# A change to a kernel

A Trainium2 kernel in raw Bass. Each change is traced through the code before it is run; then its result is given, and at the end why.

## The inputs

From the reference program:

~~~python
D_MODEL = 1024
BATCH = 1
SEQ = 512
DEPTH = 1
DEC_BATCH = 8
DEC_SEQ = 8
PAST_LEN = 256
PAGE_SIZE = 128
SSM_WIDTH = D_MODEL // 2
SSM_GROUP = 16
N_SSM_GROUPS = SSM_WIDTH // SSM_GROUP
SSM_STATE = 64
DT_MIN = 1e-3
DT_MAX = 1e-1
HEAD_DIM = 64
N_Q_HEADS = (D_MODEL // 2) // HEAD_DIM
N_KV_HEADS = 2
GQA = N_Q_HEADS // N_KV_HEADS
CMP_LEN = 32
CMP_STRIDE = 16
SLC_BLOCK = 64
TOP_N = 8
WINDOW = 512
Q_BLOCK = 128
NEG_INF = -1e30
FORCE_BONUS = 1e4
Q_W = N_Q_HEADS * HEAD_DIM
KV_W = 2 * N_KV_HEADS * HEAD_DIM
NSA_GATE_W = 3 * N_Q_HEADS
D_IN_PROJ = SSM_WIDTH + Q_W + 3 * KV_W + NSA_GATE_W + 2 * D_MODEL
N_EXPERT_GROUPS = 4
EXPERTS_PER_GROUP = 4
N_EXPERTS = N_EXPERT_GROUPS * EXPERTS_PER_GROUP
TOP_K_INNER = 2
D_FF_EXPERT = 256
MOE_CHUNK = 2048
PLE_DIM = 256
RMS_EPS = 1e-6
kernel_name = "hybrid_s5_nsa_hmoe_decode_step"
~~~

The reference program's inputs, by name, type and shape:

~~~text
x_prompt: float32 [1, 512, 1024]
x_sample: float32 [8, 8, 1024]
p_prompt: float32 [1, 1, 512, 256]
p_sample: float32 [1, 8, 8, 256]
cache_cmp_kv: float32 [1, 20, 128, 2, 2, 64]
cache_slc_kv: float32 [1, 20, 128, 2, 2, 64]
cache_win_kv: float32 [1, 8, 256, 2, 2, 64]
state_ssm: float32 [1, 8, 32, 64, 2]
page_table: int32 [8, 2]
norm1_g: float32 [1, 1024]
w_in: float32 [1, 1024, 3864]
ssm_lam_re: float32 [1, 32, 64]
ssm_lam_im: float32 [1, 32, 64]
ssm_log_dt: float32 [1, 32]
ssm_b_re: float32 [1, 32, 64, 16]
ssm_b_im: float32 [1, 32, 64, 16]
ssm_c_re: float32 [1, 32, 16, 64]
ssm_c_im: float32 [1, 32, 16, 64]
ssm_d: float32 [1, 512]
w_glu: float32 [1, 512, 512]
b_glu: float32 [1, 512]
cmp_pe: float32 [1, 2, 32, 64]
cmp_w1: float32 [1, 2, 32, 64, 64]
cmp_w2: float32 [1, 2, 64, 64]
w_ssm_out: float32 [1, 512, 1024]
w_nsa_out: float32 [1, 512, 1024]
w_o: float32 [1, 1024, 1024]
norm2_g: float32 [1, 1024]
w_route_group: float32 [1, 1024, 4]
b_route_group: float32 [1, 4]
w_route_expert: float32 [1, 1024, 16]
b_route_expert: float32 [1, 16]
w_exp_gate: float32 [1, 16, 1024, 256]
w_exp_up: float32 [1, 16, 1024, 256]
w_exp_down: float32 [1, 16, 256, 1024]
w_ple: float32 [1, 256, 1024]
w_ple_gate: float32 [1, 1024, 1024]
final_norm_g: float32 [1024]
~~~

## The kernel

This version passes the check below. Parts that the changes do not touch are left out, as marked.

~~~python
from contextlib import ExitStack
import math
import numpy as np
import concourse.bass as bass
from concourse import mybir
F32 = mybir.dt.float32
BF16 = mybir.dt.bfloat16
I32 = mybir.dt.int32
ALU = mybir.AluOpType
ACT = mybir.ActivationFunctionType
X = mybir.AxisListType.X
P = 128
D = 1024
KD = D // P
NP_, NSEQ, NDEC = 512, 8, 8
ROWS = NP_ + NSEQ * NDEC
# ... lines 17 to 20 left out
SSM_W, GRP, NG, NST = 512, 16, 32, 64
# ... lines 22 to 24 left out
NS = NG // 2
HD, NH, NKV, GQA = 64, 8, 2, 4
KVW = 256
COL_Q, COL_KV, COL_GA, COL_GB = 512, 1024, 1816, 2840
NKVG = 3 * KVW + 3 * NH
SCALE = HD ** -0.5
NEG = -1e30
CL, CS = 32, 16
# ... lines 33 to 35 left out
CJ_P = CT0 // CS
# ... lines 37 to 43 left out
RING = 6
GELU = ACT.Gelu_apprx_tanh
class Plan:
    def __init__(self):
        self.at, self.by, self.count, self.order = {}, {}, {}, []
    def add(self, key, engine):
        self.at[key] = len(self.order)
        self.order.append(key)
        self.count[engine] = self.count.get(engine, 0) + 1
        self.by[key] = (engine, self.count[engine])
    def done(self, key):
# ... lines 55 to 63 stand in the diff
ITEMS = attention_items()
GROUPS = []
for _i, _it in enumerate(ITEMS):
    if GROUPS and (ITEMS[GROUPS[-1][-1]][:3] == _it[:3]):
        GROUPS[-1].append(_i)
    else:
        GROUPS.append([_i])
# ... lines 71 to 89 stand in the diff
            steps.append(("turn", i - T_LAG))
        if 0 <= i - V_LAG < n:
            j = i - V_LAG
            steps.append(("value", j))
            if j == GROUPS[GROUP_OF[j]][-1]:
                steps.append(("gather", GROUP_OF[j]))
                if ITEMS[j][2] == 2:
                    late.append((i + O_LAG, GROUP_OF[j]))
# ... lines 98 to 103 stand in the diff
        for w in ("ga", "gb"):
            p.add((w, m, h), "act")
def gates_out(buf, n):
    return len(range(buf, n, 4))
def second_norm_steps():
    steps = []
# ... lines 110 to 119 left out
def embedding_steps():
    steps = [("product", NT - 1, 0), ("product", NT - 1, 1), ("turn", 0, 0)]
# ... lines 122 to 175 left out
    for what, i in attention_steps():
# ... lines 177 to 190 left out
    for what, t in second_norm_steps():
# ... lines 192 to 205 left out
    for what, t, c in embedding_steps():
# ... lines 207 to 214 left out
PLAN = make_plan()
# ... lines 216 to 222 left out
def build(nc, I, O):
# ... lines 224 to 234 left out
    with ExitStack() as ctx:
        def sem(name):
            return ctx.enter_context(nc.semaphore(name))
        def sb(name, shape, dt=F32, stack=ctx):
            return stack.enter_context(nc.sbuf_tensor(name, shape, dt))
        def flat(t):
            return (t if isinstance(t, bass.AP) else t[:]).rearrange("p a b -> p (a b)")
        ps = ctx.enter_context(nc.psum_tensor("ps", [P, 8, 512], F32))
        ident = sb("ident", [P, P])
        ident_b = sb("ident_b", [P, P], BF16)
        causal = sb("causal", [P, P], BF16)
# ... lines 246 to 258 left out
        hT = sb("hT", [P, KD, ROWS])
        gates = flat(hT).rearrange("p (m w n) -> p m w n", m=4, w=2)
        kv = sb("kv", [P, NT, NKVG])
        tgate = sb("tgate", [P, NT, 3 * NH])
        tgate_s = sb("tgate_s", [P, 4, 3])
        qg_t = sb("qg", [P, 2 * 4 * ROWS])
        qT = qg_t[:, 0:4 * ROWS].rearrange("p (g n) -> p g n", g=GQA)
# ... lines 266 to 304 left out
        with ExitStack() as late:
            onsaT = sb("onsaT", [P, 4, ROWS], stack=late)
            with ExitStack() as at:
                caches = sb("caches", [P, 2, NSEQ, 2, KVW], stack=at)
                kvct_t = sb("kvct", [P, 2 * CTOK], stack=at)
                kvct = kvct_t[:].rearrange("p (k n) -> p k n", k=2)
# ... lines 311 to 329 stand in the diff
                rs = sb("rs", [P, len(ITEMS)], stack=at)
                mx8 = sb("mx8", [P, NH], stack=at)
                rs8 = sb("rs8", [P, NH], stack=at)
                w8 = sb("w8", [P, 2, NH], stack=at)
                cm01 = sb("cm01", [P, 4, 32], stack=at)
                cmneg = sb("cmneg", [P, 4, 32], stack=at)
                csneg = sb("csneg", [P, 3, 32], stack=at)
# ... lines 337 to 343 stand in the diff
                mt = sb("mt", [P, 2, HALF], stack=fin_s)
                hn = sb("hn", [P, 2, D], stack=fin_s)
# ... lines 346 to 384 left out
        pe_done = sem("pe_done")
# ... lines 386 to 391 left out
        sq_done, rstd_done = sem("sum_squares"), sem("rstd_made")
# ... lines 393 to 399 stand in the diff
        gates_made, gd_out, gs_ld = sem("gates_made"), sem("gates_written"), sem("sample_gates_loaded")
        pt_ld = sem("page_table_loaded")
        w_cmp_zero, w2_ld, pe_ld, raw_ld = sem("w1_w2_zeroed"), sem("w2_loaded"), sem("embeddings_loaded"), [sem(f"raw_pages{i}") for i in range(NSEQ)]
        cache_ld = sem("caches_loaded")
# ... lines 404 to 410 stand in the diff
        lg_made, lg_exp = sem("logit_diffs"), sem("logit_exps")
# ... lines 412 to 427 left out
        def freed(key):
            last = PLAN.order[PLAN.at[key] - RING]
# ... lines 430 to 436 stand in the diff
            w_need[name] = (w_ld[i % NW], total[i % NW])
        def slot(name):
            return ring[W_AT[name] % NW]
        def wk(name, n, at=0, k=KD):
            return slot(name)[:, at:at + k * n].rearrange("p (k n) -> p k n", k=k)
# ... lines 442 to 445 left out
        def _(sp):
            xp = I["x_prompt"][0].rearrange("(t p) d -> p t d", p=P)
            xs = I["x_sample"].rearrange("s q d -> (s q) d")
            def rows(src, t, dst):
                a = src[0][:, t, :] if t < 4 else src[1]
                return sp.dma_start(dst[0:TILES[t], t, :], a)
            def load_weights(name):
# ... lines 453 to 456 left out
                def one(src, at, n, k=KD):
                    sp.dma_start(slot(name)[:, at:at + k * n].rearrange("p (k n) -> p k n", k=k),
                                 src.rearrange("(k p) n -> p k n", p=P)).then_inc(s, 16)
# ... lines 460 to 481 left out
                elif name[:3] == "w1k":
                    for h in range(NKV):
                        sp.dma_start(w1(int(name[3:]))[HD * h:HD * h + HD, :, HD * h:HD * h + HD],
                                     I["cmp_w1"][0][int(name[3:])].rearrange("i d e -> d i e")).then_inc(s, 16)
# ... lines 486 to 492 stand in the diff
                    one(w_in[:, COL_GB + at:COL_GB + at + 2 * P], 2048, 2 * P)
            for t in range(NT):
                rows((xp, xs), t, x_in).then_inc(x_ld[t], 16)
# ... lines 496 to 503 left out
            sp.wait_ge(*emptied(("kv", NT - 1, 1)))
            for n, (op, os) in enumerate(((o_cmp_p, o_cmp_s), (o_slc_p, o_slc_s), (o_win_p, None))):
                sp.dma_start(op[0, 0].rearrange("(t p) a h d -> p t (a h d)", p=P),
                             kv[:, 0:4, KVW * n:KVW * n + KVW]).then_inc(outs, 16)
                if os is not None:
                    sp.dma_start(os[0].rearrange("s q a h d -> (s q) (a h d)"),
                                 kv[0:64, 4, KVW * n:KVW * n + KVW]).then_inc(outs, 16)
# ... lines 511 to 572 left out
            load_weights("so")
            load_weights("no")
# ... lines 575 to 581 stand in the diff
                load_gates(m)
            sp.wait_ge(pe_done, PLAN.done(("o", len(GROUPS) - 1)))
            sp.wait_ge(*emptied(("o", len(GROUPS) - 1)))
            for t in range(NT):
                rows((xp, xs), t, x).then_inc(x_res, 16)
            sp.dma_start(w_rt[:, :, 0:4], I["w_route_group"][0].rearrange("(k p) n -> p k n", p=P)).then_inc(rt_ld, 16)
            sp.dma_start(w_rt[:, :, 4:20], I["w_route_expert"][0].rearrange("(k p) n -> p k n", p=P)).then_inc(rt_ld, 16)
            sp.dma_start(b_rt[:, 0:4], I["b_route_group"].broadcast_to([P, 4])).then_inc(rt_ld, 16)
            sp.dma_start(b_rt[:, 4:20], I["b_route_expert"].broadcast_to([P, 16])).then_inc(rt_ld, 16)
# ... lines 591 to 594 left out
            def load_gate_up(e, u):
                one = bass.ds(e, 1) if not isinstance(e, int) else slice(e, e + 1)
                sp.dma_start(wgu[:, u, :, :, :][:, 0], I["w_exp_gate"][0, one].rearrange("o (k p) n -> p (o k) n", p=P)).then_inc(gu_ld[u], 16)
                sp.dma_start(wgu[:, u, :, :, :][:, 1], I["w_exp_up"][0, one].rearrange("o (k p) n -> p (o k) n", p=P)).then_inc(gu_ld[u], 16)
            def load_down(e, u):
                one = bass.ds(e, 1) if not isinstance(e, int) else slice(e, e + 1)
# ... lines 601 to 635 left out
            for t in range(NT):
                sp.wait_ge(y_made, t + 1)
                dst = y_prompt[0][P * t:P * t + P, :] if t < 4 else ysm
# ... lines 639 to 641 left out
        def _(pool):
            count = [0]
            def link(ins):
                count[0] += 1
                ins.then_inc(pool_step, 1)
                pool.wait_ge(pool_step, count[0])
# ... lines 648 to 691 left out
            for n in range(NKV):
                lo, hi = HD * n, HD * (1 - n)
                for v in (w1(0), w1(1), w2):
                    pool.memset(v[lo:lo + HD, :, hi:hi + HD], 0.0).then_inc(w_cmp_zero, 1)
# ... lines 696 to 707 left out
            link(pool.iota(rowi[:, 0:1], [[0, 1]], base=0, channel_multiplier=1))
# ... lines 709 to 715 stand in the diff
                for par in range(2):
                    dstq = qpad[HD * k:HD * k + HD].rearrange("p (s two) n -> p s two n", two=2)[:, :, par,
# ... lines 718 to 723 stand in the diff
            pool.iota(row_f[:, 0], [[P, NT]], base=0, channel_multiplier=0, allow_small_or_imprecise_dtypes=True)
# ... lines 725 to 733 left out
            pool.wait_ge(pe_done, PLAN.done(("rt", NT - 1)))
            pool.wait_ge(*emptied(("first",)))
# ... lines 736 to 782 left out
        def _(pe):
# ... lines 784 to 787 left out
            def finish(ins):
                ins.then_inc(pe_done, 1)
            def product(out, pairs):
                for n, (a, b) in enumerate(pairs):
                    ins = pe.matmul(out, a, b, start=(n == 0), stop=(n == len(pairs) - 1))
                return ins
# ... lines 794 to 850 left out
            for i in range(8):
                o = begin(("k", i))
                for j in range(4):
                    s, lo = 4 * (i // 2) + j, 64 * (i % 2)
# ... lines 855 to 878 left out
            for i in range(8):
                o = begin(("y", i))
                for j in range(4):
                    s, lo = 4 * (i // 2) + j, 64 * (i % 2)
# ... lines 883 to 909 left out
            for i in range(10):
# ... lines 911 to 913 left out
                for u in range(2):
                    for k in range(2):
                        src = kv[:, 2 * i + u, P * k:P * k + P] if i < 2 else rawc[:, i - 2, u, P * k:P * k + P]
# ... lines 917 to 928 left out
            pe.wait_ge(w2_ld, 16 * NKV)
            pe.wait_ge(w_cmp_zero, 3 * NKV)
            for k in range(2):
                o = begin(("pre", k))
                pe.wait_ge(*w_need[f"w1k{k}"])
                finish(product(o[:, 0:NBLK], [(w1(k)[:, i], kvct[:, k, i:i + CS * (NBLK - 1) + 1:CS]) for i in range(CL)]))
            o = begin(("kc",))
# ... lines 936 to 944 stand in the diff
                if t < 3:
                    ins = pe.matmul(o[0:32, P * t:P * t + P], cx[:, 1, 1, j:j + 32], w2[:, 1], start=True, stop=True)
# ... lines 947 to 950 left out
            pe.wait_ge(consts, 2)
# ... lines 952 to 957 stand in the diff
                    o = begin(("kts", r, i))
                    pe.wait_ge(cache_ld, 16 * 17)
                    for j in range(4):
                        ins = pe.transpose(o[:, P * j:P * j + P], caches[:, r, 2 * i + j // 2, j % 2, 0:P], ident[:])
# ... lines 962 to 985 stand in the diff
                            pe.matmul(o[:, PAST:PAST + 64], qpad[:, 2 * b + u], kt[:, r - 1, NP_:ROWS], start=(u == 0), stop=False)
                        finish(pe.matmul(o[:, PAST:PAST + 64], ident_b[:], new_mask[:, b], start=False, stop=True))
                    else:
                        j = CJ_S + 2 * SJ * b
                        n = min(32, NBLK - j)
                        finish(product(o[:, 0:n], [(qpad[:, 2 * b + u], kc[:, j:j + n]) for u in range(2)]))
# ... lines 992 to 999 stand in the diff
                        at += n
                    finish(ins)
                elif what == "value":
                    g = GROUP_OF[i]
                    pe.wait_ge(*emptied(("t", i)))
                    if g >= 2 and i == GROUPS[g][0]:
                        pe.wait_ge(s_gath, g - 1)
# ... lines 1007 to 1019 stand in the diff
                    else:
                        ins = pe.matmul(o[:, 0:256].rearrange("p (a n) -> p a n", a=2), q[0:32, 0:P],
                                        vcs[0:32, b].unsqueeze(1).broadcast_to([32, 2, P]), start=True, stop=True)
# ... lines 1023 to 1036 stand in the diff
            for m in range(KD):
                for h in range(2):
# ... lines 1039 to 1043 left out
            pe.wait_ge(merged_made, 2 * KD)
# ... lines 1045 to 1168 left out
        def turn(eng, i, copy, take, empty):
            kind, b = ITEMS[i][0], ITEMS[i][1]
            o = take(("t", i))
            if i > V_LAG - T_LAG:
                eng.wait_ge(s_val, i - (V_LAG - T_LAG))
            q = pt[:, i % (V_LAG - T_LAG + 1)]
# ... lines 1175 to 1185 stand in the diff
                o = take(key + (k,))
# ... lines 1187 to 1193 left out
        def _(act):
            def col(ap, n):
                return ap.rearrange("(k p) -> p k", p=P)
            act.dma_start(g_cols[:, 0], col(I["norm1_g"][0], KD), allow_slow_non_contiguous=True).then_inc(gains_ld, 16)
            act.dma_start(g_cols[:, 1], col(I["norm2_g"][0], KD), allow_slow_non_contiguous=True).then_inc(gains_ld, 16)
            def take(key):
                act.wait_ge(pe_done, PLAN.done(key))
                return bank(key)
            def empty(ins):
                ins.then_inc(drained["act"], 1)
            def copy(key, dst, src):
                empty(act.activation(dst, src, ACT.Copy))
# ... lines 1206 to 1293 left out
            for m in range(4):
                for h in range(2):
                    o = take(("glu", m, h))
                    empty(act.activation(gluT[:, m, HALF * h:HALF * h + HALF], o[:, 0:HALF], ACT.Tanh,
                                         bias=stat[:, 3, m:m + 1], scale=0.5))
# ... lines 1299 to 1310 left out
            copy(None, kt[:, :, NP_:ROWS], o[:, 0:P].rearrange("p (r n) -> p r n", r=2))
# ... lines 1312 to 1318 stand in the diff
                    o = take(("s", i))
                    n = sum(item_keys(ITEMS[i]))
# ... lines 1321 to 1329 stand in the diff
                elif what == "cached":
# ... lines 1331 to 1334 left out
            for t in range(NT):
                p = TILES[t]
                act.wait_ge(*emptied(("wo", t, 1)))
                if t == 0:
                    act.wait_ge(pe_done, PLAN.done(("bb", KD - 1, 1)))
                act.activation(junk[0:p, 0:D], x[0:p, t], ACT.Square, accum_out=stat[0:p, 0, t:t + 1]).then_inc(sq_done, 1)
                act.wait_ge(sq_done, NT + t + 1)
            def take_product(t, c):
                if t >= 3:
                    act.wait_ge(pe_done, PLAN.done(("h2T", t, 1)))
# ... lines 1345 to 1413 left out
        def _(dve):
            count = [0]
            def link(ins):
                count[0] += 1
                ins.then_inc(dve_step, 1)
                dve.wait_ge(dve_step, count[0])
            def tt(out, a, b, op):
                return dve.tensor_tensor(out, a, b, op)
# ... lines 1422 to 1424 left out
            def empty(ins):
                ins.then_inc(drained["dve"], 1)
# ... lines 1427 to 1439 left out
            lr, li, dt, er, an, kk, ra, rb, mg, sn, cs, den, t0, t1, cr, ci, a1 = (sm[:, j] for j in range(17))
# ... lines 1441 to 1497 left out
            sc = [P, NS, GRP]
# ... lines 1499 to 1579 left out
            dve.wait_ge(masks, 1)
# ... lines 1581 to 1589 left out
            tt(new_mask[:], nmk[:, 1], nmk[:, 2], ALU.add).then_inc(row_masks, 1)
# ... lines 1591 to 1594 left out
            for k in range(2):
                o = take(("pre", k))
# ... lines 1597 to 1631 stand in the diff
                            dve.wait_ge(*emptied(("s", i - 3)))
# ... lines 1633 to 1635 left out
                        dve.tensor_reduce(nm[:, i:i + 1], sct[:, 0:32], axis=X, op=ALU.max, negate=True).then_inc(s_max, 1)
                elif what == "turn" and i % 2:
                    turn(dve, i, lambda d, s: dve.tensor_copy(d, s), take, empty)
                elif what == "gather":
                    g = i
                    last = GROUPS[g][-1]
                    kind, b, r, h = ITEMS[last]
# ... lines 1643 to 1695 stand in the diff
                    cut = slice(HALF * h, HALF * h + HALF)
# ... lines 1697 to 1868 left out
def kernel(**inputs):
# ... lines 1870 to 1872 left out
    arrays, ins, outs = {}, {}, []
# ... lines 1874 to 1876 left out
        ins[name] = nc.dram_tensor(f"in_{name}", a.shape, mybir.dt.from_np(a.dtype), kind="ExternalInput").ap()
    for i, shape in enumerate(_OUTS):
        outs.append(nc.dram_tensor(f"out_{i}", shape, F32, kind="ExternalOutput").ap())
# ... lines 1880 to 1882 left out
~~~

## The check

Each version is built for the chip and then run in the instruction-level simulator with its race detector on. The run must end, and the outputs must be finite and agree with the reference within bounds. A version can fail by a data race, a semaphore race, a deadlock, NaN or inf, wrong values, a read of memory that it has not written, or a refusal by the build. The simulator fills memory that was never written with NaN and refuses most reads of bytes that still belong to an earlier tile.

## Change 1, to the kernel above

~~~diff
--- before.py
+++ after.py
@@ -55,9 +55,6 @@
         return self.at[key] + 1
 def attention_items():
     items = []
-    for b in range(4):
-        items += [("c", b, 0, 0)]
-        items += [("p", b, r, h) for r in (1, 2) for h in range(NH)]
     for t in range(NSEQ // 2):
         items += [("sc", t, 0, 0), ("s", t, 1, 0), ("s", t, 2, 0)]
     return items
@@ -71,19 +68,11 @@
 GROUP_OF = {i: g for g, m in enumerate(GROUPS) for i in m}
 T_LAG, V_LAG, O_LAG = 3, 5, 2
 def item_keys(it):
-    kind, b = it[0], it[1]
-    if kind == "p":
-        return [128] * (b + 1)
-    if kind == "c":
-        return [128, 128]
-    return [32] if kind == "sc" else [128, 128, 64]
+    return [32] if it[0] == "sc" else [128, 128, 64]
 def attention_steps():
-    steps, late = [], []
+    steps, late = [("cached", i) for i in range(8)], []
     n = len(ITEMS)
-    first = [it[0] for it in ITEMS].index("sc")
     for i in range(n + V_LAG + O_LAG):
-        if 0 <= i - (first - 8) < 8:
-            steps.append(("cached", i - (first - 8)))
         if i < n:
             steps.append(("score", i))
         if 0 <= i - T_LAG < n:
@@ -98,6 +87,48 @@
         if late and late[0][0] == i:
             steps.append(("out", late.pop(0)[1]))
     return steps
+UNITS = [(b, r, half) for b in range(4) for r in (1, 2) for half in range(2)]
+U_LAG, PBUFS, PTS = 2, 3, 6
+def unit_chunks(u):
+    b, r, half = UNITS[u]
+    return (["c"] if r == 1 else []) + list(range(b + 1))
+def prompt_steps():
+    steps = []
+    for i in range(len(UNITS) + U_LAG):
+        if i < len(UNITS):
+            b, r, half = UNITS[i]
+            if (r, half) == (1, 0):
+                steps.append(("cs", b, 0))
+            steps.append(("s", i, 0))
+            if (r, half) == (1, 0):
+                steps.append(("cw", b, 0))
+        v = i - U_LAG
+        if v >= 0:
+            chunks = unit_chunks(v)
+            for k, c in enumerate(chunks):
+                steps.append(("t", v, c))
+                if k:
+                    steps.append(("v", v, chunks[k - 1]))
+            steps.append(("v", v, chunks[-1]))
+            if UNITS[v][1:] == (2, 1):
+                steps.append(("o", UNITS[v][0], 0))
+        if i < len(UNITS):
+            steps.append(("w", i, 0))
+    return steps
+PROMPT = prompt_steps()
+SLOT_OF, TURN_OF, TAKEN_BY = {}, {}, {}
+for _w, _i, _c in PROMPT:
+    if _w == "cs":
+        SLOT_OF["c", _i] = len(SLOT_OF)
+    elif _w == "s":
+        for _k in range(2):
+            SLOT_OF["s", _i, _k] = len(SLOT_OF)
+    elif _w == "t":
+        TURN_OF[_i, _c] = len(TURN_OF)
+        _e = "act" if _c == 3 else "dve"
+        TAKEN_BY[_i, _c] = (_e, 1 + sum(_x == _e for _x, _ in TAKEN_BY.values()))
+N_SLOTS, N_TURNS = len(SLOT_OF), len(TURN_OF)
+N_TAKEN = {e: sum(x == e for x, _ in TAKEN_BY.values()) for e in ("act", "dve")}
 KD_A = 3
 def gate_jobs(p, m):
     for h in range(2):
@@ -311,19 +342,24 @@
                 kts = kvct_t[:, 0:2 * NSEQ * PAST].rearrange("p (r s n) -> p r s n", r=2, s=NSEQ)
                 pe_r = flat(hT)[0:2 * CL, 4096:4096 + 2 * HD].rearrange("p (u d) -> p u d", u=2)
                 w2 = flat(hT)[:, 4224:4224 + 2 * P].rearrange("p (k e) -> p k e", k=2)
-                cxr = sb("cxr", [P, 4, 32], stack=at)
                 rawc = flat(hT)[:, 0:NSEQ * 2 * KVW].rearrange("p (s u n) -> p s u n", s=NSEQ, u=2)
                 cx = sb("cx", [P, 2, 2, NBLK], stack=at)
                 cc = sb("cc", [P, 2], stack=at)
                 kc = sb("kc", [P, NBLK], stack=at)
-                vcbd = sb("vcbd", [P, NKV, GQA, HD], stack=at)
+                kcbd = sb("kcbd", [P, NKV, 32], stack=at)
+                vcp = sb("vcp", [32, P], stack=at)
                 vcs = sb("vcs", [32, 4, P], stack=at)
                 kt = sb("kt", [P, 2, ROWS], stack=at)
                 qpad = sb("qpad", [P, NSEQ, P], stack=at)
-                pb = sb("pb", [P, T_LAG + 1, 512], stack=at)
-                pt = sb("pt", [P, V_LAG - T_LAG + 1, 512], stack=at)
-                ob = sb("ob", [P, 2, 512], stack=at)
-                tmp_o = sb("tmp_o", [P, 512], stack=at)
+                work = sb("work", [P, 10, 512], stack=at)
+                probs = [flat(hT)[:, 0:2048], flat(hT)[:, 2048:4096], flat(work[:, 0:4])]
+                ptp = work[:, 4:10]
+                pb, pt, ob, tmp_o = work[:, 0:4], work[:, 4:7], work[:, 7:9], work[:, 9]
+                pc = sb("pc", [P, 256], stack=at)
+                nm_p = sb("nm_p", [P, N_SLOTS, 2], stack=at)
+                rs_p = sb("rs_p", [P, N_SLOTS, 2], stack=at)
+                w_p = sb("w_p", [P, len(UNITS), 2, 2], stack=at)
+                w_c = sb("w_c", [P, NH], stack=at)
                 sct = sb("sct", [P, 256], stack=at)
                 osd = sb("osd", [P, 2, 2, HD], stack=at)
                 nm = sb("nm", [P, len(ITEMS)], stack=at)
@@ -337,7 +373,7 @@
                 sel4 = sb("sel4", [P, 4], stack=at)
                 rowi = sb("rowi", [P, 3], I32, stack=at)
                 rowf = sb("rowf", [P, 4], stack=at)
-                nmk = pb[:].rearrange("p i n -> p (i n)")[:, 0:3 * 4 * 64].rearrange("p (i j n) -> p i j n", i=3, j=4)
+                nmk = flat(work[:, 0:4])[:, 0:3 * 4 * 64].rearrange("p (i j n) -> p i j n", i=3, j=4)
             with ExitStack() as fin_s:
                 merged = sb("merged", [P, KD, ROWS], stack=fin_s)
                 x = sb("x", [P, NT, D], stack=fin_s)
@@ -393,7 +429,6 @@
         u_out, uc_ld, k_out, w_toep = sem("u_written"), sem("u_by_chunks"), [sem(f"taps_written{u}") for u in range(2)], sem("toeplitz_loaded")
         dt_done, angles, trig = sem("dt_made"), sem("angles_made"), sem("sin_cos_made")
         powers, v_made, g_made = sem("powers_made"), sem("v_made"), sem("g_made")
-        half_done = sem("first_kv_head_done")
         ucg_made = sem("u_by_groups")
         w_zero, ud_made, walked, y_gelu = sem("toeplitz_zeroed"), sem("skip_made"), sem("states_walked"), sem("y_activated")
         glu_made, fin_out, outs = sem("glu_made"), sem("states_written"), sem("outputs_written")
@@ -404,7 +439,11 @@
         cmp_g = sem("cmp_gelu")
         masks, row_masks, qpad_made = sem("masks_made"), sem("row_masks_made"), sem("qpad_made")
         bglu_half, si_made = sem("glu_bias_halved"), sem("silu_made")
-        s_max, s_prob, s_val, s_gath = sem("score_max"), sem("probabilities"), sem("values_done"), sem("values_taken")
+        s_max, s_val, s_gath = sem("score_max"), sem("values_done"), sem("values_taken")
+        pr_scores, pr_max, pr_exp, pr_wts = sem("prompt_scores"), sem("prompt_max"), sem("prompt_exp"), sem("prompt_weights")
+        pr_scaled, pc_ready, pr_turned, pr_values = sem("prompt_scaled"), sem("compressed_scaled"), sem("prompt_turned"), sem("prompt_values")
+        pr_took = {"dve": sem("prompt_taken_dve"), "act": sem("prompt_taken_act")}
+        pr_out, pr_taken = sem("prompt_out"), sem("prompt_out_taken")
         osd_made = sem("sample_outputs")
         merged_made = sem("merged_made")
         x_res, hn_made = sem("x_reloaded"), sem("hn_made")
@@ -430,7 +469,7 @@
             return drained[PLAN.by[last][0]], PLAN.by[last][1]
         def emptied(key):
             return drained[PLAN.by[key][0]], PLAN.by[key][1]
-        w_parts = {"g%d" % i: 2 for i in range(KD // 2)} | {"q": KD * NKV, "w1k0": NKV, "w1k1": NKV}
+        w_parts = {"g%d" % i: 2 for i in range(KD // 2)} | {"q": KD * NKV, "w1k0": NKV, "w1k1": NKV, "no": NKV}
         w_need, total = {}, [0] * NW
         for i, (name, _) in enumerate(WEIGHTS):
             total[i % NW] += 16 * w_parts.get(name, 1)
@@ -486,7 +525,9 @@
                 elif name == "so":
                     one(I["w_ssm_out"][0], 0, D, 4)
                 elif name == "no":
-                    one(I["w_nsa_out"][0], 0, D, 4)
+                    for h in range(NKV):
+                        sp.dma_start(wk("no", D, 0, 4)[HD * h:HD * h + HD],
+                                     I["w_nsa_out"][0].rearrange("(h m d) n -> h d m n", h=NKV, m=GQA)[h]).then_inc(s, 16)
                 else:
                     at = 2 * P * int(name[1:])
                     one(w_in[:, COL_GA + at:COL_GA + at + 2 * P], 0, 2 * P)
@@ -575,7 +616,7 @@
             load_weights("wo0")
             def load_gates(m):
                 sp.dma_start(gates[:, m % 4], tg_dram[m]).then_inc(tg_ld[m % 4], 16)
-            sp.wait_ge(pe_done, PLAN.done(("vcs",)))
+            sp.wait_ge(pr_turned, N_TURNS)
             for b in range(4):
                 sp.wait_ge(tg_out[b], 16 * gates_out(b, 2 * KD))
             for m in range(4):
@@ -709,7 +750,7 @@
             link(pool.iota(csneg[:, 0, :], [[1, 32]], base=0, channel_multiplier=0, allow_small_or_imprecise_dtypes=True))
             pool.iota(nmk[:, 0], [[-16, 4], [1, 64]], base=0, channel_multiplier=0,
                       allow_small_or_imprecise_dtypes=True).then_inc(masks, 1)
-            pool.memset(vcbd[:], 0.0).then_inc(masks, 1)
+            pool.memset(kcbd[:], 0.0).then_inc(masks, 1)
             link(pool.memset(qpad[:], 0.0))
             pool.wait_ge(*emptied(("q", 3, 1)))
             for k in range(NKV):
@@ -718,6 +759,13 @@
                                 64 * par + 32 * k:64 * par + 32 * k + 32].rearrange("p s (g q) -> p s g q", g=GQA)
                     srcq = qT[HD * k:HD * k + HD, :, NP_:ROWS].rearrange("p g (s two q) -> p s two g q", two=2, q=NDEC)[:, :, par]
                     pool.tensor_copy(dstq, srcq).then_inc(qpad_made, 1)
+            for what, i, _ in PROMPT:
+                if what == "w":
+                    n = P * (UNITS[i][0] + 1)
+                    p4 = probs[i % PBUFS][:, 0:4 * n].rearrange("p (h n) -> p h n", h=4)
+                    pool.wait_ge(pr_wts, i + 1)
+                    pool.tensor_tensor(p4, p4, w_p[:, i].rearrange("p a b -> p (a b)").unsqueeze(2).broadcast_to([P, 4, n]), ALU.mult
+                                       ).then_inc(pr_scaled, 1)
             pool.wait_ge(pe_done, PLAN.done(("o", len(GROUPS) - 1)))
             pool.wait_ge(*emptied(("o", len(GROUPS) - 1)))
             pool.iota(slot_no[:], [[1, P]], base=1, channel_multiplier=0, allow_small_or_imprecise_dtypes=True)
@@ -936,9 +984,8 @@
             pe.wait_ge(cmp_g, 1)
             finish(pe.matmul(o[:, 0:NBLK], w2[:, 0], cx[:, 0, 1], start=True, stop=True))
             o = begin(("vcp",))
-            pe.wait_ge(cmp_g, 3)
-            finish(pe.matmul(o[:, 0:P], cxr[:].rearrange("p g j -> p (g j)"), w2[:, 1],
-                             start=True, stop=True))
+            pe.wait_ge(cmp_g, 2)
+            finish(pe.matmul(o[0:32, 0:P], cx[:, 1, 1, CJ_P:CJ_P + 32], w2[:, 1], start=True, stop=True))
             o = begin(("vcs",))
             for t in range(4):
                 j = CJ_S + 2 * SJ * t
@@ -952,6 +999,75 @@
             pe.wait_ge(row_masks, 1)
             pe.wait_ge(qpad_made, 4)
             pe.wait_ge(*emptied(("vcs",)))
+            for what, i, c in PROMPT:
+                if what == "cs":
+                    at = SLOT_OF["c", i]
+                    if at >= 2:
+                        pe.wait_ge(pr_exp, at - 1)
+                    for m in range(GQA):
+                        ins = pe.matmul(ps[:, 2 * (at % 2), 64 * m:64 * m + 64], qT[:, m, P * i:P * i + P],
+                                        kcbd[:].rearrange("p k j -> p (k j)"), start=True, stop=True)
+                    ins.then_inc(pr_scores, 1)
+                elif what == "s":
+                    b, r, half = UNITS[i]
+                    n = P * (b + 1)
+                    for k in range(2):
+                        at = SLOT_OF["s", i, k]
+                        if at >= 2:
+                            pe.wait_ge(pr_exp, at - 1)
+                        for kh in range(NKV):
+                            pe.matmul(ps[:, 2 * (at % 2) + kh, n - P:n], ident_b[:], causal[:], start=True, stop=False,
+                                      skip_group_check=True)
+                    for k in range(2):
+                        at = SLOT_OF["s", i, k]
+                        for kh in range(NKV):
+                            lo = HD * kh
+                            ins = pe.matmul(ps[:, 2 * (at % 2) + kh, 0:n], qT[lo:lo + HD, 2 * half + k, P * b:P * b + P],
+                                            kt[lo:lo + HD, r - 1, 0:n], start=False, stop=True, skip_group_check=True)
+                        ins.then_inc(pr_scores, 1)
+                elif what == "t":
+                    at = TURN_OF[i, c]
+                    if at >= 2:
+                        last = [k for k in TURN_OF if TURN_OF[k] == at - 2][0]
+                        pe.wait_ge(pr_took[TAKEN_BY[last][0]], TAKEN_BY[last][1])
+                    b, r, half = UNITS[i]
+                    n = P * (b + 1)
+                    if c == "c":
+                        pe.wait_ge(pc_ready, b + 1)
+                    else:
+                        pe.wait_ge(pr_scaled, i + 1)
+                    for kh in range(NKV):
+                        for k in range(2):
+                            to = P * (2 * kh + k)
+                            if c == "c":
+                                src = 32 * (2 * (2 * half + k) + kh)
+                                ins = pe.transpose(ps[0:32, 4 + at % 2, to:to + P], pc[:, src:src + 32], ident[:])
+                            else:
+                                src = (2 * k + kh) * n + P * c
+                                ins = pe.transpose(ps[:, 4 + at % 2, to:to + P], probs[i % PBUFS][:, src:src + P], ident[:])
+                    ins.then_inc(pr_turned, 1)
+                elif what == "v":
+                    at = TURN_OF[i, c]
+                    pe.wait_ge(pr_took[TAKEN_BY[i, c][0]], TAKEN_BY[i, c][1])
+                    b, r, half = UNITS[i]
+                    first = (r, half) == (1, 0) and c == "c"
+                    if first and b >= 2:
+                        pe.wait_ge(pr_taken, b - 1)
+                    vcol = KVW * r + P
+                    rows = 32 if c == "c" else P
+                    for kh in range(NKV):
+                        lo = HD * kh
+                        v = vcp[0:32, lo:lo + HD] if c == "c" else kv[:, c, vcol + lo:vcol + lo + HD]
+                        ins = pe.matmul(ps[lo:lo + HD, 6 + b % 2, 256 * half:256 * half + 256], v,
+                                        ptp[0:rows, at % PTS, 256 * kh:256 * kh + 256], start=first, stop=(r == 2 and c == b),
+                                        skip_group_check=True)
+                    ins.then_inc(pr_values, 1)
+                elif what == "o":
+                    pe.sem_inc(pr_out, 1)
+            pe.wait_ge(pr_exp, N_SLOTS)
+            for eng in ("act", "dve"):
+                pe.wait_ge(pr_took[eng], N_TAKEN[eng])
+            pe.wait_ge(pr_taken, 4)
             for what, i in attention_steps():
                 if what == "cached":
                     r, i = i // 4, i % 4
@@ -962,24 +1078,9 @@
                     finish(ins)
                     continue
                 kind, b, r, h = ITEMS[i] if what in ("score", "turn", "value") else ITEMS[GROUPS[i][0]]
-                kh, m = h // GQA, h % GQA
-                lo = HD * kh
                 if what == "score":
                     o = begin(("s", i))
-                    if kind == "p":
-                        n = P * (b + 1)
-                        pe.matmul(o[:, 0:n], qT[lo:lo + HD, m, P * b:P * b + P], kt[lo:lo + HD, r - 1, 0:n], start=True, stop=False)
-                        finish(pe.matmul(o[:, n - P:n], ident_b[:], causal[:], start=False, stop=True))
-                    elif kind == "c":
-                        for hh in range(NH):
-                            if hh == GQA:
-                                ins.then_inc(half_done, 1)
-                                pe.wait_ge(half_done, b + 1)
-                            l = HD * (hh // GQA)
-                            ins = pe.matmul(o[:, 32 * hh:32 * hh + 32], qT[l:l + HD, hh % GQA, P * b:P * b + P],
-                                            kc[l:l + HD, CJ_P:CJ_P + 32], start=True, stop=True)
-                        finish(ins)
-                    elif kind == "s":
+                    if kind == "s":
                         pe.wait_ge(*emptied(("kts", 1, 3)))
                         product(o[:, 0:PAST], [(qpad[:, 2 * b + u], kts[:, r - 1, 2 * b + u]) for u in range(2)])
                         for u in range(2):
@@ -992,8 +1093,6 @@
                 elif what == "turn":
                     o = begin(("t", i))
                     pe.wait_ge(*emptied(("s", i)))
-                    if kind == "c":
-                        pe.wait_ge(s_prob, b + 1)
                     at = 0
                     for c, n in enumerate(item_keys(ITEMS[i])):
                         ins = pe.transpose(o[0:n, P * c:P * c + P], pb[:, i % (T_LAG + 1), at:at + n], ident[:])
@@ -1007,13 +1106,7 @@
                     o = ps[:, RING + g % 2, :]
                     vcol = KVW * r + P
                     q = pt[:, i % (V_LAG - T_LAG + 1)]
-                    if kind == "p":
-                        ins = product(o[:, HD * h:HD * h + HD],
-                                      [(q[:, P * c:P * c + P], kv[:, c, vcol + lo:vcol + lo + HD]) for c in range(b + 1)])
-                    elif kind == "c":
-                        for k in range(NKV):
-                            ins = pe.matmul(o[:, 256 * k:256 * k + 256], q[:, P * k:P * k + P], vcbd[:, k], start=True, stop=True)
-                    elif kind == "s":
+                    if kind == "s":
                         ins = product(o[:, 0:256].rearrange("p (a n) -> p a n", a=2),
                                       [(q[:, P * c:P * c + P], caches[:, r - 1, 2 * b:2 * b + 2, c, P:KVW]) for c in range(2)]
                                       + [(q[0:64, 256:384], kv[0:64, 4, vcol:vcol + P].unsqueeze(1).broadcast_to([64, 2, P]))])
@@ -1023,14 +1116,8 @@
                     ins.then_inc(s_val, 1)
                 elif what == "out":
                     o = begin(("o", i))
-                    if b < 4 and kind == "p":
-                        pe.wait_ge(s_gath, i + 1)
-                        pe.wait_ge(osd_made, b + 1)
-                        for k in range(4):
-                            ins = pe.transpose(o[:, P * k:P * k + P], ob[:, b % 2, P * k:P * k + P], ident[:])
-                    else:
-                        pe.wait_ge(osd_made, 4 + b + 1)
-                        ins = pe.transpose(o[:, 0:P], osd[:, b % 2], ident[:])
+                    pe.wait_ge(osd_made, b + 1)
+                    ins = pe.transpose(o[:, 0:P], osd[:, b % 2], ident[:])
                     finish(ins)
             pe.wait_ge(*emptied(("o", len(GROUPS) - 1)))
             pe.wait_ge(glu_made, 8)
@@ -1175,11 +1262,15 @@
             if kind == "s":
                 copy(q[:, 0:256], o[:, 0:256])
                 empty(copy(q[0:64, 256:384], o[0:64, 256:384]))
-            elif kind == "sc":
+            else:
                 empty(copy(q[0:32, 0:P], o[0:32, 0:P]))
-            else:
-                n = P * len(item_keys(ITEMS[i]))
-                empty(copy(q[:, 0:n], o[:, 0:n]))
+        def turned_probs(eng, i, c, copy):
+            at = TURN_OF[i, c]
+            rows = 32 if c == "c" else P
+            eng.wait_ge(pr_turned, at + 1)
+            if at >= PTS:
+                eng.wait_ge(pr_values, at - PTS + 1)
+            copy(ptp[0:rows, at % PTS], ps[0:rows, 4 + at % 2, :]).then_inc(pr_took[TAKEN_BY[i, c][0]], 1)
         def turned_norm(dve, t, key, which, take, empty):
             p = TILES[t]
             for k in range(2):
@@ -1312,7 +1403,25 @@
             for k in range(2):
                 act.wait_ge(*emptied(("pre", k)))
                 act.activation(cx[:, k, 1], cx[:, k, 0], GELU).then_inc(cmp_g, 1)
-            act.activation(cxr[:], cx[:, 1, 0, CJ_P:CJ_P + 32].unsqueeze(1).broadcast_to([P, 4, 32]), GELU).then_inc(cmp_g, 1)
+            for what, i, c in PROMPT:
+                if what == "cs":
+                    act.wait_ge(pr_max, SLOT_OF["c", i] + 1)
+                    if i:
+                        act.wait_ge(pr_turned, TURN_OF[4 * i - 3, "c"] + 1)
+                    act.activation(pc[:], sct[:], ACT.Exp).then_inc(pr_exp, 1)
+                elif what == "s":
+                    n = P * (UNITS[i][0] + 1)
+                    if i >= PBUFS:
+                        act.wait_ge(pr_turned, TURN_OF[i - PBUFS, unit_chunks(i - PBUFS)[-1]] + 1)
+                    for k in range(2):
+                        at = SLOT_OF["s", i, k]
+                        act.wait_ge(pr_max, at + 1)
+                        for kh in range(NKV):
+                            ins = act.activation(probs[i % PBUFS][:, (2 * k + kh) * n:(2 * k + kh) * n + n], ps[:, 2 * (at % 2) + kh, 0:n],
+                                                 ACT.Exp, bias=nm_p[:, at, kh:kh + 1], accum_out=rs_p[:, at, kh:kh + 1])
+                        ins.then_inc(pr_exp, 1)
+                elif what == "t" and TAKEN_BY[i, c][0] == "act":
+                    turned_probs(act, i, c, lambda d, v: act.activation(d, v, ACT.Copy))
             for what, i in attention_steps():
                 if what == "score":
                     kind = ITEMS[i][0]
@@ -1321,9 +1430,7 @@
                     if i > T_LAG:
                         act.wait_ge(pe_done, PLAN.done(("t", i - T_LAG - 1)))
                     act.wait_ge(s_max, i + 1)
-                    if kind == "c":
-                        empty(act.activation(pb[:, i % (T_LAG + 1), 0:n], sct[:, 0:n], ACT.Exp))
-                    elif kind == "sc":
+                    if kind == "sc":
                         empty(act.activation(pb[:, i % (T_LAG + 1), 0:n], sct[:, 0:n], ACT.Exp, bias=nm[:, i:i + 1], accum_out=rs[:, i:i + 1]))
                     else:
                         empty(act.activation(pb[:, i % (T_LAG + 1), 0:n], o[:, 0:n], ACT.Exp, bias=nm[:, i:i + 1], accum_out=rs[:, i:i + 1]))
@@ -1597,35 +1704,63 @@
                 link(dve.tensor_copy(cc[:, k:k + 1], o[:, 0:1]))
                 empty(dve.tensor_scalar(cx[:, k, 0], o[:, 0:NBLK], cc[:, k:k + 1], None, ALU.add))
             o = take(("kc",))
+            dve.wait_ge(masks, 2)
+            for k in range(NKV):
+                dve.tensor_copy(kcbd[HD * k:HD * k + HD, k], o[HD * k:HD * k + HD, CJ_P:CJ_P + 32])
             empty(dve.tensor_copy(kc[:], o[:, 0:NBLK]))
             o = take(("vcp",))
-            dve.wait_ge(masks, 2)
-            for g in range(4):
-                ins = dve.tensor_copy(vcbd[32 * g:32 * g + 32, :, g], o[32 * g:32 * g + 32, 0:P].rearrange("p (k n) -> p k n", k=NKV))
-            empty(ins)
+            empty(dve.tensor_copy(vcp[:], o[0:32, 0:P]))
             o = take(("vcs",))
             link(dve.memset(vcs[:], 0.0))
             dve.tensor_copy(vcs[:, 0:3], o[0:32, 0:3 * P].rearrange("p (t n) -> p t n", t=3))
             empty(dve.tensor_copy(vcs[0:31, 3], o[0:31, 3 * P:4 * P]))
             dve.wait_ge(gs_ld, 16 * 16)
             dve.wait_ge(gates_made, NT + 2)
+            h8 = [P, NH, 32]
+            sv = sct[:].rearrange("p (h j) -> p h j", h=NH)
+            pv = pc[:].rearrange("p (h j) -> p h j", h=NH)
+            def gates_of(b, r):
+                return tgate[:, b].rearrange("p (k m r) -> p r m k", k=NKV, m=GQA)[:, r]
+            for what, i, c in PROMPT:
+                if what == "cs":
+                    at = SLOT_OF["c", i]
+                    dve.wait_ge(pr_scores, at + 1)
+                    v = ps[:, 2 * (at % 2), 0:256].rearrange("p (h j) -> p h j", h=NH)
+                    link(tt(sv, v, cmneg[:, i:i + 1].broadcast_to(h8), ALU.add))
+                    link(dve.tensor_reduce(mx8[:], sv, axis=X, op=ALU.max))
+                    tt(sv, sv, mx8[:].unsqueeze(2).broadcast_to(h8), ALU.subtract).then_inc(pr_max, 1)
+                elif what == "s":
+                    n = P * (UNITS[i][0] + 1)
+                    for k in range(2):
+                        at = SLOT_OF["s", i, k]
+                        dve.wait_ge(pr_scores, at + 1)
+                        dve.tensor_reduce(nm_p[:, at], ps[:, 2 * (at % 2):2 * (at % 2) + 2, 0:n], axis=X, op=ALU.max, negate=True
+                                          ).then_inc(pr_max, 1)
+                elif what == "cw":
+                    dve.wait_ge(pr_exp, SLOT_OF["c", i] + 1)
+                    link(dve.tensor_reduce(rs8[:], pv, axis=X, op=ALU.add))
+                    link(tt(pv, pv, cm01[:, i:i + 1].broadcast_to(h8), ALU.mult))
+                    link(dve.reciprocal(w_c[:], rs8[:]))
+                    link(tt(w_c[:].rearrange("p (m k) -> p m k", k=NKV), w_c[:].rearrange("p (m k) -> p m k", k=NKV), gates_of(i, 0), ALU.mult))
+                    tt(pv, pv, w_c[:].unsqueeze(2).broadcast_to(h8), ALU.mult).then_inc(pc_ready, 1)
+                elif what == "w":
+                    b, r, half = UNITS[i]
+                    at = SLOT_OF["s", i, 0]
+                    dve.wait_ge(pr_exp, at + 2)
+                    link(dve.reciprocal(w_p[:, i], rs_p[:, at:at + 2]))
+                    tt(w_p[:, i], w_p[:, i], gates_of(b, r)[:, 2 * half:2 * half + 2], ALU.mult).then_inc(pr_wts, 1)
+                elif what == "t" and TAKEN_BY[i, c][0] == "dve":
+                    turned_probs(dve, i, c, lambda d, v: dve.tensor_copy(d, v))
+                elif what == "o":
+                    dve.wait_ge(pr_out, i + 1)
+                    dve.tensor_copy(onsaT[:, :, P * i:P * i + P], ps[:, 6 + i % 2].rearrange("p (m n) -> p m n", m=4)).then_inc(pr_taken, 1)
             for what, i in attention_steps():
                 if what == "score":
                     kind, b, r, h = ITEMS[i]
                     o = take(("s", i))
                     n = sum(item_keys(ITEMS[i]))
-                    if kind in "ps":
+                    if kind == "s":
                         dve.tensor_reduce(nm[:, i:i + 1], o[:, 0:n], axis=X, op=ALU.max, negate=True).then_inc(s_max, 1)
-                    elif kind == "c":
-                        v = o[:, 0:256].rearrange("p (h j) -> p h j", h=NH)
-                        sv = sct[:].rearrange("p (h j) -> p h j", h=NH)
-                        pv = pb[:, i % (T_LAG + 1), 0:256].rearrange("p (h j) -> p h j", h=NH)
-                        link(tt(sv, v, cmneg[:, b:b + 1].broadcast_to([P, NH, 32]), ALU.add))
-                        link(dve.tensor_reduce(mx8[:], sv, axis=X, op=ALU.max))
-                        tt(sv, sv, mx8[:].unsqueeze(2).broadcast_to([P, NH, 32]), ALU.subtract).then_inc(s_max, 1)
-                        dve.wait_ge(*emptied(("s", i)))
-                        link(dve.tensor_reduce(rs8[:], pv, axis=X, op=ALU.add))
-                        tt(pv, pv, cm01[:, b:b + 1].broadcast_to([P, NH, 32]), ALU.mult).then_inc(s_prob, 1)
                     else:
                         m = min(32, NBLK - (CJ_S + 2 * SJ * b))
                         if b:
@@ -1643,53 +1778,31 @@
                     o = ps[:, RING + g % 2, :]
                     dve.wait_ge(s_val, last + 1)
                     w = w8[:, g % 2]
-                    if kind in "cp":
-                        src = rs8[:] if kind == "c" else rs[:, GROUPS[g][0]:last + 1]
-                        link(dve.reciprocal(w, src))
-                        link(tt(w, w, tgate[:, b, r:3 * NH:3], ALU.mult))
-                        wb = w.unsqueeze(2).broadcast_to([P, NH, HD])
-                        ov = o.rearrange("p (h n) -> p h n", h=NH)
-                        dst = ob[:, b % 2] if r == 0 else tmp_o[:]
-                        if r == 0 and b >= 2:
-                            dve.wait_ge(*emptied(("o", GROUP_OF[ITEMS.index(("p", b - 2, 2, NH - 1))])))
-                        ins = tt(dst.rearrange("p (h n) -> p h n", h=NH), ov, wb, ALU.mult)
-                        ins.then_inc(s_gath, 1)
-                        dve.wait_ge(s_gath, g + 1)
-                        if r:
-                            ins = tt(ob[:, b % 2], ob[:, b % 2], tmp_o[:], ALU.add)
-                            if r == 2:
-                                ins.then_inc(osd_made, 1)
-                            else:
-                                link(ins)
-                    else:
-                        link(dve.reciprocal(w[:, 0:1], rs[:, last:last + 1]))
-                        link(dve.tensor_scalar(w[:, 4:8], sel4[:], w[:, 0:1], tgate_s[:, b, r:r + 1], ALU.mult, ALU.mult))
-                        wb = w[:, 4:8].unsqueeze(2).broadcast_to([P, 4, HD])
-                        ov = o[:, 0:256].rearrange("p (h n) -> p h n", h=4)
-                        dst = ob[:, b % 2, 0:256] if r == 0 else tmp_o[:, 0:256]
-                        ins = tt(dst.rearrange("p (h n) -> p h n", h=4), ov, wb, ALU.mult)
-                        ins.then_inc(s_gath, 1)
-                        dve.wait_ge(s_gath, g + 1)
-                        if r:
-                            link(tt(ob[:, b % 2, 0:256], ob[:, b % 2, 0:256], tmp_o[:, 0:256], ALU.add))
-                        if r == 2:
-                            ow = ob[:, b % 2, 0:256].rearrange("p (h n) -> p n h", h=4)
-                            if b >= 2:
-                                dve.wait_ge(*emptied(("o", GROUP_OF[ITEMS.index(("s", b - 2, 2, 0))])))
-                            dve.tensor_reduce(osd[:, b % 2, 0], ow, axis=X, op=ALU.add)
-                            dve.tensor_reduce(osd[:, b % 2, 1], ow, axis=X, op=ALU.add).then_inc(osd_made, 1)
+                    link(dve.reciprocal(w[:, 0:1], rs[:, last:last + 1]))
+                    link(dve.tensor_scalar(w[:, 4:8], sel4[:], w[:, 0:1], tgate_s[:, b, r:r + 1], ALU.mult, ALU.mult))
+                    wb = w[:, 4:8].unsqueeze(2).broadcast_to([P, 4, HD])
+                    ov = o[:, 0:256].rearrange("p (h n) -> p h n", h=4)
+                    dst = ob[:, b % 2, 0:256] if r == 0 else tmp_o[:, 0:256]
+                    ins = tt(dst.rearrange("p (h n) -> p h n", h=4), ov, wb, ALU.mult)
+                    ins.then_inc(s_gath, 1)
+                    dve.wait_ge(s_gath, g + 1)
+                    if r:
+                        link(tt(ob[:, b % 2, 0:256], ob[:, b % 2, 0:256], tmp_o[:, 0:256], ALU.add))
+                    if r == 2:
+                        ow = ob[:, b % 2, 0:256].rearrange("p (h n) -> p n h", h=4)
+                        if b >= 2:
+                            dve.wait_ge(*emptied(("o", GROUP_OF[ITEMS.index(("s", b - 2, 2, 0))])))
+                        dve.tensor_reduce(osd[:, b % 2, 0], ow, axis=X, op=ALU.add)
+                        dve.tensor_reduce(osd[:, b % 2, 1], ow, axis=X, op=ALU.add).then_inc(osd_made, 1)
                 elif what == "out":
-                    kind, b, r, h = ITEMS[GROUPS[i][0]]
+                    b = ITEMS[GROUPS[i][0]][1]
                     o = take(("o", i))
-                    if kind == "p":
-                        empty(dve.tensor_copy(onsaT[:, :, P * b:P * b + P], o.rearrange("p (k n) -> p k n", k=4)))
-                    else:
-                        at = NP_ + 2 * NDEC * b
-                        for e in range(2):
-                            dv = onsaT[HD * e:HD * e + HD, :, at:at + 2 * NDEC].rearrange("p k (a q) -> p a k q", a=2)
-                            sv = o[HD * e:HD * e + HD, 0:P].rearrange("p (a k e q) -> p a k e q", a=2, k=4, e=2)[:, :, :, e]
-                            ins = dve.tensor_copy(dv, sv)
-                        empty(ins)
+                    at = NP_ + 2 * NDEC * b
+                    for e in range(NKV):
+                        dv = onsaT[HD * e:HD * e + HD, :, at:at + 2 * NDEC].rearrange("p m (a q) -> p a m q", a=2)
+                        so = o[HD * e:HD * e + HD, 0:P].rearrange("p (a k m q) -> p a k m q", a=2, k=NKV, m=GQA)[:, :, e]
+                        ins = dve.tensor_copy(dv, so)
+                    empty(ins)
             for m in range(KD):
                 for h in range(2):
                     dve.wait_ge(tg_ld[m % 4], 16 * (m // 4 + 1))
~~~

### Trace

1. Hunks in order.
- Prompt items leave `attention_items`, and `cached` steps move to the front.
- `UNITS`, `prompt_steps`, `SLOT_OF`, `TURN_OF` and `TAKEN_BY` appear.
- SBUF: `cxr` and `vcbd` go. `kcbd`, `vcp`, `work`, `pc`, `nm_p`, `rs_p`, `w_p` and `w_c` come. `probs[0:2]` alias `hT`, and `probs[2]`, `ptp`, `pb`, `pt`, `ob`, `tmp_o` and `nmk` alias `work`.
- Semaphores: `half_done` and `s_prob` go, twelve `pr_*`/`pc_ready` come.
- "no" is loaded by two DMAs in a new row order. The gate reload waits on `pr_turned`.
- Pool clears `kcbd` and scales probabilities.
- PE gets prompt scores (banks 0-3), turns (4, 5), values (6, 7) and `pr_out`.
- ACT, DVE and the sample output copy are rewritten to match.

2. Space. `work` is 10 x 2048 B, equal to the old 4+3+2+1 buffers. Removed: 512 + 2048, plus `nm` and `rs` shrinking from 80 to 12 columns (544). Added: 256+512+1024+288+288+256+32 = 2656. The total falls.

3. Counts. `SLOT_OF` has 4 + 32 = 36 slots: cs0 is 0, unit 0 is 1 and 2, unit 1 is 3 and 4, cs1 is 9. PE waits `pr_exp, at - 1` before slot `at`, which is the exp of slot at-2. Slot 2 waits for 1, the compressed exp, which itself waited for `pr_max`, so DVE has left bank 0. The last slot, 35, waits for 34. The pair of banks is free each time.

4. Can PE, DVE, ACT and Pool lock up? In iteration i, PE does s(i), then the turns of i-2. ACT's exp of unit i waits for the last turn of i-3, issued by PE in iteration i-1. Pool waits `pr_wts` i+1, given by DVE's w(i) in iteration i, two iterations before PE needs `pr_scaled`. Before cs of block b, ACT waits for `TURN_OF[4*b - 3, "c"]`, unit (b-1, 1, 1), turned in iteration 4b-1. No cycle appears.

5. Score accumulation. The mask matmul has `start=True` on columns n-P:n, and the score follows with `start=False` over 0:n. For b = 2 the mask writes 256:384. Under the Trainium skill's PSUM page the start clears the bits of the whole bank in all four quadrants, so columns 0:256 are overwritten and 256:384 added. The two heads (row tiles 0 and 64) write different banks, so these scores create no row-tile conflict. The compressed score uses K=128 against block-diagonal `kcbd`, so losing `half_done` creates no row-tile conflict there.

6. Value accumulation. The start occurs only at (1, 0, "c"). kh=0 clears quadrants 0 and 1, kh=1 clears 2 and 3. Half 1's first write to columns 256:512 finds clear bits and overwrites. For b = 2, bank 6 is reused after `pr_taken` 1, block 0's copy. Values are sound.

7. Head order. The compressed columns are 64m + 32k + j, so the index is 2m+k. `gates_of` yields [m, k], and the turn source 32*(2*(2*half+k)+kh) agrees. `probs` uses (2k+kh)*n, and `w_p` is [k, kh]. `ptp` column 256kh+128k lands at output column 256*half+128k on partitions 64kh. "no" is loaded as (h d) by m, and the sample copy splits (a k m q) = 2*2*4*8 = 128 likewise. All agree.

8. Turn buffers. Values run in the order of turns, so `pr_values, at - PTS + 1` covers the reader of slot at-6. Turn bank reuse waits for the taker of turn at-2 by its own count. The last chunk of a unit has its wait on `pr_took` before its value matmul.

9. Aliases. `probs[2]` covers `nmk`, whose DVE readers precede the `pr_max` that ACT awaits. `rawc` and `hT` are read by PE before `pr_scores`. The gate reload waits for all turns, after the last read of `probs[0]` and `probs[1]`, and `w2` was read earlier still. At the start of sample work PE waits for `pr_exp`, both `pr_took` and `pr_taken` 4, so banks 0-7 are free.

10. Earlier ring banks. PE waits `emptied(("vcs",))`, which covers DVE's drains. ACT's earlier drains precede its gelus, and PE waited `cmp_g, 2`. `kcbd` is zeroed before `masks` 2, filled before the `kc` drain, and read after `vcs`. `vcp` is written on all 32 rows.

11. Who tells DVE that a block's output is complete? The last value matmul of block 0, unit 3, chunk 0, carries `.then_inc(pr_values, 1)`. Next PE runs `pe.sem_inc(pr_out, 1)`, attached to no matmul. DVE at "o" runs `dve.wait_ge(pr_out, i + 1)` and then copies `ps[:, 6 + i % 2]`. Is there another wait on `pr_values` that covers this? DVE's turn copies wait only for `at - PTS + 1`, six turns back. For block 0, turns number 1+1 (unit 0), 2, 1, 1: six in all, 0 to 5. The last value needs `pr_values` 6, and DVE has waited for none of them since at < 6. `pr_took` runs from DVE to PE and does not help.

12. Is the bare increment a completion signal? The Trainium skill's PSUM page says that a sequencer-only instruction, a semaphore op among them, waits only for earlier instructions to be dispatched. The increment can fire with the matmul in flight. So the kh=0 and kh=1 matmuls into bank 6 are unordered with DVE's read of that bank. That is a race and a bank collision. No PE wait stands between the last `v` and `sem_inc`. The same gap occurs for b = 1, 2 and 3; at b = 3 the last turns are again ahead of the `pr_values` waits.

13. Remaining. The sample pipeline has 12 single-item groups. `s_gath` g-1, `s_val` last+1 and `osd_made` b+1 match, and `sc` at i = 3t waits for `("s", i - 3)`, the previous `sc`. The unseen plan lines cannot be checked. "no" counts 32 in `w_need`.

14. Weighing. Arithmetic, layouts, slots and liveness all close. The one open edge is `pr_out`: DVE's copy to `onsaT` is ordered only after the dispatch of the last value matmul. With the race detector on, the forecast is a data race on bank 6 at block 0. The doubt is whether the simulator treats the bare increment as ordered after the matmul's completion, in which case the version would pass.

Verdict before the run: it fails with a data race (chance of passing: 36 in 100).

### Result

The version failed with a data race.

~~~text
PsumBankConflict: PSUM bank conflict (core 0): DVE READ(ps) and the earlier PE WRITE(ps) both use PSUM bank 6, partitions 0-31, and nothing orders them: the earlier instruction is PE instruction #1060 and engine DVE is only synchronized with PE instructions through #1059.
Prior Instruction I-2520 :  PE Matmult wait:S[prompt_taken_dve]>=6 out=[dt.float32@ps_set+3328:[[4096, 64], [1, 256]]] in=[dt.float32@work_set+4608:[[5120, 128], [1, 256]], dt.float32@kv_set+640:[[3960, 128], [1, 64]]] start_tensor_calc=False stop_tensor_calc=True tile_size=(128, 64) tile_position=(0, 0) 
Current Instruction I-5469 : DVE TensorCopy wait:S[prompt_out]>=1 out=[dt.float32@onsaT_set:[[2304, 128], [576, 4], [1, 128]]] in=[dt.float32@ps_set+3072:[[4096, 128], [1, 512]]]  update:S[prompt_out_taken]++1
~~~

## Trying a fix

Step 12 names it: PE #1060 is the kh=0 matmul into bank 6, prompt_out is the bare increment, and the DVE TensorCopy follows only #1059. The kh=1 matmul behind it already increments pr_values, so DVE must wait for that count. No other printed PE step uses sem_inc.

~~~diff
--- before.py
+++ after.py
@@ -444,5 +444,5 @@
         pr_scaled, pc_ready, pr_turned, pr_values = sem("prompt_scaled"), sem("compressed_scaled"), sem("prompt_turned"), sem("prompt_values")
         pr_took = {"dve": sem("prompt_taken_dve"), "act": sem("prompt_taken_act")}
-        pr_out, pr_taken = sem("prompt_out"), sem("prompt_out_taken")
+        pr_taken = sem("prompt_out_taken")
         osd_made = sem("sample_outputs")
         merged_made = sem("merged_made")
@@ -1063,6 +1063,4 @@
                                         skip_group_check=True)
                     ins.then_inc(pr_values, 1)
-                elif what == "o":
-                    pe.sem_inc(pr_out, 1)
             pe.wait_ge(pr_exp, N_SLOTS)
             for eng in ("act", "dve"):
@@ -1753,5 +1751,5 @@
                     turned_probs(dve, i, c, lambda d, v: dve.tensor_copy(d, v))
                 elif what == "o":
-                    dve.wait_ge(pr_out, i + 1)
+                    dve.wait_ge(pr_values, TURN_OF[4 * i + 3, i] + 1)
                     dve.tensor_copy(onsaT[:, :, P * i:P * i + P], ps[:, 6 + i % 2].rearrange("p (m n) -> p m n", m=4)).then_inc(pr_taken, 1)
             for what, i in attention_steps():
~~~

Each value step increments pr_values once, in turn order. The four copies then wait for 6, 16, 30 and 48, each carried by the block's last kh=1 matmul, which completes after kh=0. That matmul needs only turn copies that precede the output copy, so no cycle arises. Later increments come from PE after the counted ones. The remaining risk is a fault hidden in the later blocks, the sample phase or left-out lines. Chance of passing: 80 in 100.

The patched version passed the check.

The run confirms that waiting for `pr_values` orders the output copies; the patched version was not run on a chip. It cures the fault, adds no order beyond the need and keeps all of the change. No other printed place needs it. In block 3 ACT takes the last turn, 47, in its own queue, and that copy does not wait for the output copy, so no cycle arises there either.

## Why change 1 failed

The deciding rule is in the Trainium skill's PSUM page: a semaphore operation on the sequencer waits only until earlier instructions are dispatched, so the signal belongs on the producing instruction or on a drain. Before the change the value matmul carried `ins.then_inc(s_val, 1)`, and DVE waited `s_val, last + 1`. By the same page a chip is exposed too: the copy can collide with the write on bank and quadrant and take wrong data.

The trace in hindsight. The forecast was right. Step 11 decided it by asking what tells DVE that the block is complete, and step 12 supplied the rule.

The recounts agree: 36 slots with cs1 at 9, and 2656 bytes added against 3104 removed. At b = 3 the gap is real too: there are 48 turns, and the latest `pr_values` wait that a DVE turn copy makes is 41, at turn 46.

Step 14's doubt, whether the simulator orders a bare increment after the matmul, is settled: it does not. Steps 9, 10 and 13 rest partly on left-out lines. The patched version supports them in the simulator only.

To carry over. When a change hands a PSUM bank from PE to another engine, check that the increment the reader waits for implies the completion of the last matmul that writes the bank: it may sit on that matmul, on a later one or on a drain, but not on a bare semaphore instruction with neither a wait for that completion nor an explicit drain before it.
